# A change to a kernel

A Trainium2 kernel in raw Bass. Each change is traced through the code before it is run; then its result is given, and at the end why.

## The inputs

From the reference program:

~~~python
D_MODEL = 1024
BATCH = 1
SEQ = 1024
DEPTH = 1
CHUNK = 64
Q_BLOCK = 128
MEM_LEN = 256
POOL_WIDTH = D_MODEL
POOL_WINDOWS = (2, 4, 8, 16)
POOL_GROUPS = len(POOL_WINDOWS)
POOL_GROUP_DIM = POOL_WIDTH // POOL_GROUPS
DIFF_HEADS = 8
DIFF_HEAD_DIM = 64
DIFF_WIDTH = DIFF_HEADS * 2 * DIFF_HEAD_DIM
LAMBDA_INIT_BASE = 0.8
LAMBDA_INIT_AMP = 0.6
LAMBDA_INIT_RATE = 0.3
REL_BUCKETS = 32
REL_MAX_DIST = 128
CROSS_HEADS = 4
CROSS_HEAD_DIM = D_MODEL // CROSS_HEADS
D_FF = 4 * D_MODEL
IN_WIDTH = POOL_WIDTH + 3 * DIFF_WIDTH
EPS = 1e-6
NEG_INF = -1e30
kernel_name = "hybrid_pool_diffattn_gated_encoder"
_drawn_inputs = setup_inputs
def setup_inputs(seed: int = 0) -> dict:
    key = jax.random.key(seed)
    ks = jax.random.split(key, 32)
    f32 = jnp.float32
    def nrm(k, shape, fan_in):
        return jax.random.normal(k, shape, f32) * (fan_in ** -0.5)
    def gain(k, shape):
        return 1.0 + 0.05 * jax.random.normal(k, shape, f32)
    L = DEPTH
    return {
        "x": jax.random.normal(ks[0], (BATCH, SEQ, D_MODEL), f32),
        "mem": jax.random.normal(ks[1], (BATCH, MEM_LEN, D_MODEL), f32),
        "norm_mix_g": gain(ks[2], (L, D_MODEL)),
        "w_in": nrm(ks[3], (L, D_MODEL, IN_WIDTH), D_MODEL),
        "w_pool_group": nrm(ks[4], (L, POOL_GROUPS, POOL_GROUP_DIM, POOL_GROUP_DIM), POOL_GROUP_DIM),
        "pool_scale": gain(ks[5], (L, POOL_WIDTH)),
        "w_a_proj": nrm(ks[6], (L, POOL_WIDTH, D_MODEL), POOL_WIDTH),
        "lambda_q1": 0.1 * jax.random.normal(ks[7], (L, DIFF_HEAD_DIM), f32),
        "lambda_k1": 0.1 * jax.random.normal(ks[8], (L, DIFF_HEAD_DIM), f32),
        "lambda_q2": 0.1 * jax.random.normal(ks[9], (L, DIFF_HEAD_DIM), f32),
        "lambda_k2": 0.1 * jax.random.normal(ks[10], (L, DIFF_HEAD_DIM), f32),
        "subln_g": gain(ks[11], (L, 2 * DIFF_HEAD_DIM)),
        "rel_bias": 0.1 * jax.random.normal(ks[12], (REL_BUCKETS, DIFF_HEADS), f32),
        "w_b_proj": nrm(ks[13], (L, DIFF_WIDTH, D_MODEL), DIFF_WIDTH),
        "w_gate": nrm(ks[14], (L, D_MODEL, 2 * D_MODEL), D_MODEL),
        "b_gate": 0.01 * jax.random.normal(ks[15], (L, 2 * D_MODEL), f32),
        "w_out": nrm(ks[16], (L, D_MODEL, D_MODEL), D_MODEL),
        "norm_cross_g": gain(ks[17], (L, D_MODEL)),
        "norm_mem_g": gain(ks[18], (L, D_MODEL)),
        "w_cq": nrm(ks[19], (L, D_MODEL, D_MODEL), D_MODEL),
        "w_ckv": nrm(ks[20], (L, D_MODEL, 2 * D_MODEL), D_MODEL),
        "w_co": nrm(ks[21], (L, D_MODEL, D_MODEL), D_MODEL),
        "norm_mlp_g": gain(ks[22], (L, D_MODEL)),
        "w_ff1": nrm(ks[23], (L, D_MODEL, D_FF), D_MODEL),
        "w_ff2": nrm(ks[24], (L, D_FF, D_MODEL), D_FF),
        "final_norm_g": gain(ks[25], (D_MODEL,)),
    }
def setup_inputs(seed=0):
    import zlib
    import numpy as np
    out = dict(_drawn_inputs(seed))
    spreads = {}
    factors = {'lambda_k1': 200.0,
     'lambda_q2': 8.0,
     'lambda_k2': 8.0,
     'subln_g': 2.698,
     'b_gate': 8.0,
     'norm_cross_g': 8.0,
     'norm_mem_g': 8.0,
     'lambda_q1': 64.0,
     'norm_mlp_g': 6.488}
    for name, (base, spread) in spreads.items():
        noise = np.random.default_rng([zlib.crc32(name.encode()), seed]).standard_normal(out[name].shape)
        drawn = base * np.exp(spread * noise) if base else spread * noise
        out[name] = __import__('jax').numpy.asarray(drawn.astype(out[name].dtype))
    for name, factor in factors.items():
        out[name] = (out[name] * factor).astype(out[name].dtype)
    return out
~~~

## The kernel

This version passes the check below. Parts that the changes do not touch are left out, as marked.

~~~python
from contextlib import ExitStack
import concourse.bass as bass
from concourse import mybir
F32 = mybir.dt.float32
F32R = mybir.dt.float32r
ALU = mybir.AluOpType
ACT = mybir.ActivationFunctionType
AX = mybir.AxisListType
P = 128
S = 1024
D = 1024
KT = D // P
ST = S // P
HALF = 512
HEADS = 8
DH = 64
MEM = 256
CHEADS = 4
CDH = D // CHEADS
CSTEPS = CHEADS * ST // 2
CHUNKS = 4
GROUPS = 4
# ... lines 23 to 26 left out
BL = BW + P
ZP = 16
J_QKV = 0
J_MIXB = J_QKV + 3 * HEADS
J_U = J_MIXB + 2 * KT
J_GRP = J_U + KT
J_MIXA = J_GRP + 2
J_OUT = J_MIXA + 2 * KT
J_CQ = J_OUT + KT
J_CKV = J_CQ + KT
J_CO = J_CKV + 2 * KT
# ... lines 38 to 40 left out
H_U = 2 * J_U
H_GRP = 2 * J_GRP
H_MIXA = H_GRP + 16
H_OUT = H_MIXA + 4 * KT
H_CQ = H_OUT + 2 * KT
H_CKV = H_CQ + 2 * KT
# ... lines 47 to 50 left out
def build(nc, x, mem, norm_mix_g, w_in, w_pool_group, pool_scale, w_a_proj,
# ... lines 52 to 55 left out
    with ctx:
        origin = (nc.sbuf_base + 63) // 64 * 64
        sizes = {}
        def at(name, shape, dt, offset):
            n = 4
            for s in shape[1:]:
                n *= s
            sizes[name] = (offset, offset + n)
            return nc.alloc_sbuf_tensor_at(name, shape, dt, offset=origin + offset)
        K = 1024
        RX, RY, RR, RW, RL = 0, 64 * K, 128 * K, 160 * K, 184 * K
        XH = at("x_hi", [P, KT, S], F32R, RX)
        XL = at("x_lo", [P, KT, S], F32R, RX + 32 * K)
        YH = at("y_hi", [P, KT, S], F32R, RY)
        YL = at("y_lo", [P, KT, S], F32R, RY + 32 * K)
        XN = at("x_natural", [P, ST, D], F32, RR)
        O32 = at("attn_out", [P, HEADS, S], F32, RR)
        M32 = at("gated_sum", [P, KT, S], F32, RR)
        HT = at("residual", [P, KT, S], F32, RR)
        WR = at("w_raw", [P, 2, KT, P], F32, RW)
        WH = at("w_hi", [P, 2, KT, P], F32R, RW + 8 * K)
        WL = at("w_lo", [P, 2, KT, P], F32R, RW + 16 * K)
# ... lines 78 to 84 left out
        IDN = small("ident", [P, P])
        ONES = small("ones", [P, 8])
        CC = small("vectors", [P, 8 * KT + 1])
        GV = CC[:, 0:5 * KT].rearrange("p (i k) -> p i k", k=KT)
        PSC = CC[:, 5 * KT:6 * KT]
        BG = CC[:, 6 * KT:8 * KT]
        GSUB = small("subln", [P, 1])
        SS = small("sum_squares", [P, 8])
        VAR = small("variance", [P, 8])
        SQR = small("root", [P, 8])
        R8 = small("rstd", [P, 8])
        LAM = small("lambda_parts", [P, 8])
# ... lines 97 to 100 left out
        LFREE = o
        QA = at("q_stack", [P, 2, S], F32R, RY)
        KH = at("k_hi_twice", [P, 2, S], F32R, RY + 8 * K)
        KL = at("k_lo_twice", [P, 2, S], F32R, RY + 16 * K)
        ATH = at("probs_t_hi", [P, ST, 2 * P], F32R, RY + 24 * K)
# ... lines 106 to 109 left out
        VL = at("v_lo", [P, ST, P], F32R, LFREE + 8 * K)
        Q32 = at("q_full", [P, S], F32, LFREE)
        K32 = at("k_full", [P, S], F32, LFREE + 4 * K)
        VT = at("v_t", [P, S], F32, LFREE)
# ... lines 114 to 121 left out
        GF = at("first_gates", [P, 2, S], F32, LFREE)
        GT = at("gate_in", [P, 2, HALF], F32, LFREE)
        GS = at("gate", [P, 2, HALF], F32, LFREE + 4 * K)
        AT32 = at("gated_a", [P, 2, HALF], F32, LFREE + 8 * K)
        U32 = at("u_padded", [P, ZP + S], F32, LFREE)
# ... lines 127 to 133 stand in the diff
        CQ32 = at("cq_full", [P, 2, HALF], F32, LFREE)
        MN = at("mem_natural", [P, 2, D], F32, LFREE + 8 * K)
        MSQ = at("mem_squared", [P, D], F32, LFREE + 4 * K)
        MTH = at("mem_t_hi", [P, KT, MEM], F32R, RY)
        MTL = at("mem_t_lo", [P, KT, MEM], F32R, RY + 8 * K)
        CKH = at("ck_hi", [P, KT, MEM], F32R, RY + 16 * K)
        CKL = at("ck_lo", [P, KT, MEM], F32R, RY + 24 * K)
        CVH = at("cv_hi", [P, 2, D], F32R, RY + 32 * K)
        CVL = at("cv_lo", [P, 2, D], F32R, RY + 40 * K)
        CVT = at("cv_t", [P, KT, MEM], F32, RY + 50 * K)
        CP = at("cross_probs", [P, 2, 2 * MEM], F32, RY + 58 * K)
        PTH = at("cross_probs_t_hi", [P, 2, S], F32R, LFREE)
# ... lines 146 to 148 left out
        HG = at("h_gained", [P, KT, S], F32, RY)
# ... lines 150 to 152 left out
        row_scratch = nc.dram_tensor("row_scratch", (HEADS, BL), F32, kind="Internal").ap()
        bias_scratch = nc.dram_tensor("bias_scratch", (HEADS, P * (BL + 1)), F32, kind="Internal").ap()
        def bank(name, n=1):
            return ctx.enter_context(nc.psum_tensor(name, [P, n * 512], F32))
        G = [bank("half0"), bank("half1")]
        SC = bank("score_banks", 2)
# ... lines 159 to 164 stand in the diff
        w_loaded = [sem("w_loaded_even"), sem("w_loaded_odd")]
        w_hi_split = sem("w_hi_split")
        w_split = sem("w_split")
        half_done = sem("half_done")
        half_read = sem("half_read")
# ... lines 170 to 184 left out
        rstd_ready = sem("rstd_ready")
# ... lines 186 to 220 left out
        summed = sem("summed")
        pad_set = sem("pad_set")
        pool_step = sem("pool_step")
        pooled = sem("pooled")
# ... lines 225 to 231 stand in the diff
        acc_zeroed = sem("acc_zeroed")
        h_hi = sem("h_hi")
        h_sq = sem("h_sq")
        h_lo = sem("h_lo")
# ... lines 236 to 238 left out
        mem_loaded = sem("mem_loaded")
        mem_sq = sem("mem_sq")
        mem_scaled = sem("mem_scaled")
# ... lines 242 to 244 left out
        ck_hi = sem("ck_hi")
        cvt_ready = sem("cvt_ready")
        cv_hi = sem("cv_hi")
        cv_lo = sem("cv_lo")
# ... lines 249 to 261 left out
        e_sq = sem("e_sq")
        e_acc = sem("e_acc")
        e_gained = sem("e_gained")
        et_ready = sem("et_ready")
# ... lines 266 to 271 stand in the diff
            return w[:, c0:c0 + P].rearrange("(k p) n -> p k n", p=P)
        w_in_, w_gate_, w_out_, w_a_, w_b_ = w_in[0], w_gate[0], w_out[0], w_a_proj[0], w_b_proj[0]
        w_cq_, w_ckv_, w_co_, w1_, w2_ = w_cq[0], w_ckv[0], w_co[0], w_ff1[0], w_ff2[0]
        def pairs(p):
            return (ST - 1 - p) // 2 + 1
# ... lines 277 to 282 stand in the diff
            for t in range(4):
                sp.dma_start(XN[:, t, :], x_rows[t]).then_inc(x_loaded[t], 16)
            sp.dma_start(IDN[:], identity).then_inc(ident_loaded, 16)
            row = 0
# ... lines 287 to 291 left out
            sp.dma_start(WR[:, 0], cols(w_in_, D)).then_inc(w_loaded[0], 16)
            for t in range(4, ST):
                sp.dma_start(XN[:, t, :], x_rows[t]).then_inc(x_loaded[t], 16)
            sp.dma_start(WR[:, 1], cols(w_in_, 2 * D)).then_inc(w_loaded[1], 16)
# ... lines 296 to 301 left out
            def load_w(src, slot, t=None):
                if t is not None:
                    sp.wait_ge(w_split, t - 1)
# ... lines 305 to 309 left out
            src = row_scratch[0:1, 0:1]
# ... lines 311 to 315 left out
            def bias_view(h, p0, n, width):
                src = bias_scratch[h, P - 1 + BL * p0:P - 1 + BL * p0 + 1]
# ... lines 318 to 321 left out
            def head_loads(h, c, par):
                t = J_QKV + 3 * h
                src = row_scratch[bass.ds(h, 1), 0:1]
# ... lines 325 to 332 left out
                sp.dma_start(BT[64:128, 0:S], bias_at(h, 64, 64, S)).then_inc(bias_loaded, 16)
            def bias_at(h, p0, n, width):
                src = bias_scratch[bass.ds(h, 1), P - 1 + BL * p0:P - 1 + BL * p0 + 1]
# ... lines 336 to 340 left out
            def loop_loads(t0, n, views):
                with sp.Fori(0, n) as i:
                    for s_, v in enumerate(views(i)):
                        load_w(v, s_, t0 + 2 * i + s_)
            def c_at(w, c):
                return w[:, bass.ds(c, P)].rearrange("(k p) n -> p k n", p=P)
            for j in range(2):
                load_w(cols(w_gate_, D + j * P), j, J_MIXB + j)
            for j in range(2):
                load_w(cols(w_b_, j * P), j, J_MIXB + 2 + j)
# ... lines 351 to 362 stand in the diff
            x_cols = x[0].rearrange("(t p) d -> p t d", p=P)
            for j in range(2):
                load_w(cols(w_out_, j * P), j, J_OUT + j)
            for j in range(2):
                sp.wait_ge(summed, 2 * KT)
                sp.dma_start(XC[:, j], x_cols[:, :, j * P:(j + 1) * P]).then_inc(xcol_loaded[j], 16)
            with sp.Fori(1, KT // 2) as i:
                for j in range(2):
                    load_w(c_at(w_out_, i * 2 * P + j * P), j, J_OUT + 2 * i + j)
                    sp.wait_ge(half_done, H_OUT + 4 * i + 2 * j - 2)
                    sp.dma_start(XC[:, j], x_cols[:, :, bass.ds(i * 2 * P + j * P, P)]).then_inc(xcol_loaded[j], 16)
            loop_loads(J_CQ, KT // 2, lambda i: (c_at(w_cq_, i * 2 * P), c_at(w_cq_, i * 2 * P + P)))
            sp.wait_ge(rows_read, 2 * N_CROSS)
            for j in range(2):
                sp.dma_start(MN[:, j, :], mem[0, j * P:(j + 1) * P, :]).then_inc(mem_loaded, 16)
# ... lines 378 to 395 left out
        def _(pool):
            nc.gpsimd.memset(BT[:], 8 * NEG).then_inc(mask_set, 1)
            def split(slot, t, loaded, freed):
                pool.wait_ge(w_loaded[slot], loaded)
                if freed is not None:
                    pool.wait_ge(half_done, freed)
                own_wait(nc.gpsimd.tensor_scalar(WH[:, slot], WR[:, slot], 1.0, 1.0, ALU.mult,
                                                 ALU.mult), mask_set, 1).then_inc(w_hi_split, 1)
                pool.wait_ge(w_hi_split, t + 1)
                nc.gpsimd.tensor_tensor(WL[:, slot], WR[:, slot], WH[:, slot].bitcast(F32),
                                        ALU.subtract).then_inc(w_split, 1)
            def k_hi_copy(h):
                pool.wait_ge(w_split, 3 * h + 3)
                for m in range(2):
# ... lines 410 to 412 left out
                    own_wait(nc.gpsimd.tensor_scalar(KH[rr, m, :], KH[r, m, :].bitcast(F32), 1.0, 1.0, ALU.mult,
                                                     ALU.mult), mask_set, 1).then_inc(k_hi_copied, 1)
# ... lines 415 to 425 left out
            for t in range(3 * (HEADS - 1), 3 * HEADS):
                split(t % 2, t, 16 * (t // 2) + 16, 2 * t - 2)
            k_hi_copy(HEADS - 1)
            with pool.Fori(J_MIXB // 2, J_GRP // 2) as i:
                for j in range(2):
# ... lines 431 to 437 stand in the diff
                with pool.Fori(1, (t1 - t0) // 2) as i:
                    for j in range(2):
# ... lines 440 to 446 stand in the diff
            mm = nc.tensor.matmul
            def job_half(slot, hf, ah, al, ks=range(KT), ready=None, fresh=True):
                r = slice(hf * HALF, (hf + 1) * HALF)
                acc = G[hf][:, :]
                for k in ks:
                    if ready is not None:
                        ready(k)
                    mm(acc, WH[:, slot, k, :], ah[:, k, r], start=fresh and k == 0, stop=False)
                    mm(acc, WH[:, slot, k, :], al[:, k, r], start=False, stop=False)
                    ins = mm(acc, WL[:, slot, k, :], ah[:, k, r], start=False, stop=(k == KT - 1))
                if ks[-1] == KT - 1:
                    ins.then_inc(half_done, 1)
            def start_half(t, H):
                if t is not None:
                    pe.wait_ge(w_split, t + 1)
                if H is not None:
                    pe.wait_ge(half_read, H - 1)
            def job(slot, t, H, ah, al, ready=None):
                for hf in range(2):
                    start_half(t if hf == 0 else None, H + hf)
                    job_half(slot, hf, ah, al, ready=(lambda k, hf=hf: ready(hf, k)) if ready else None)
# ... lines 468 to 478 left out
            def x_transposes(hf, k):
# ... lines 480 to 482 left out
                for t in range(4):
# ... lines 484 to 486 left out
                    ins = nc.tensor.transpose(TB[n % 4][:, t * P:(t + 1) * P],
# ... lines 488 to 491 left out
            def rows(hf, bank=NB):
                for t in range(4):
                    ins = mm(bank[:, t * P:(t + 1) * P], R8[:, 4 * hf + t:4 * hf + t + 1].to_broadcast([P, P]),
                             IDN[:], start=True, stop=True)
                ins.then_inc(rows_ready, 1)
            def stats(sq, t0=0, n=ST):
                for t in range(n):
                    ins = mm(NB[:, t0 + t:t0 + t + 1], sq[:, t * P:(t + 1) * P], ONES[:, 0:1], start=True,
# ... lines 500 to 518 left out
            def v_transposes(h):
                pe.wait_ge(half_read, 6 * h + 6)
                pe.wait_ge(probs_t_read, 8 * h)
                for t in range(ST):
                    ins = nc.tensor.transpose(TP[:, t * P:(t + 1) * P], VT[:, t * P:(t + 1) * P], IDN[:])
                ins.then_inc(vt_ready, 1)
            def scores(h, p, m):
# ... lines 526 to 532 left out
                for c in range(0, kl, HALF):
                    w = min(HALF, kl - c)
                    mm(SC[:, c:c + w], QA[:, m, q * P:(q + 1) * P], KH[:, m, c:c + w], start=True, stop=False)
                    ins = mm(SC[:, c:c + w], QA[:, m, q * P:(q + 1) * P], KL[:, m, c:c + w],
                             start=False, stop=True)
                ins.then_inc(scores_ready, 1)
            def probs_t(h, p):
# ... lines 540 to 543 left out
                for t in range(2 * pairs(p)):
                    ins = nc.tensor.transpose(TP[:, t * P:(t + 1) * P], PM0[:, p % 3, t * P:(t + 1) * P], IDN[:])
                ins.then_inc(probs_t_ready, 1)
            def attend(h, g):
# ... lines 548 to 550 left out
                for t in range(nb):
                    mm(OP[:, 0:2 * P], VH[:, t, :], ATH[:, t, :], start=(t == 0), stop=False)
                    mm(OP[:, 0:2 * P], VH[:, t, :], ATL[:, t, :], start=False, stop=False)
                    ins = mm(OP[:, 0:2 * P], VL[:, t, :], ATH[:, t, :], start=False, stop=(t == nb - 1))
                ins.then_inc(out_ready, 1)
            def piece(par, h, i):
# ... lines 557 to 561 left out
                job_half(slot, hf, XH, XL, ks=[2 * kk, 2 * kk + 1])
            def head_norm(h, hf):
                if hf == 0:
                    pe.wait_ge(rstd_ready, h + 2)
                else:
# ... lines 567 to 573 stand in the diff
                    for _ in range(n):
                        if made < (24 if more else 16):
                            piece(par, h, made)
                            made += 1
                for p in range(ST):
# ... lines 579 to 616 left out
            job(0, J_MIXB + 2, H_MIXB + 4, YH, YL, ready=y_tile_ready)
            job(1, J_MIXB + 3, H_MIXB + 6, YH, YL)
            with pe.Fori(2, KT) as i:
                job(0, i * 2 + J_MIXB, i * 4 + H_MIXB, XH, XL)
                job(1, i * 2 + (J_MIXB + 1), i * 4 + (H_MIXB + 2), YH, YL)
            jobs(J_U, H_U, KT // 2, XH, XL)
            n = H_GRP
# ... lines 624 to 646 stand in the diff
            def out_job(slot, t, H, loaded, ready=None):
                for hf in range(2):
                    start_half(t if hf == 0 else None, H + hf)
                    if hf == 0:
                        pe.wait_ge(xcol_loaded[slot], loaded)
                    for t4 in range(4):
                        mm(G[hf][:, t4 * P:(t4 + 1) * P], XC[:, slot, 4 * hf + t4, :], IDN[:],
# ... lines 654 to 660 stand in the diff
                    out_job(j, i * 2 + (J_OUT + j), i * 4 + (H_OUT + 2 * j), i * 16 + 16)
            def normed_first_job(t, H, norm, rows0, ready, acc_count):
                start_half(t, H)
                job_half(0, 0, YH, YL, ready=lambda k: ready(0, k))
                pe.wait_ge(h_acc, acc_count)
# ... lines 666 to 668 left out
                pe.wait_ge(rstd_ready, norm)
# ... lines 670 to 672 left out
                rows(1)
            normed_first_job(J_CQ, H_CQ, N_CROSS, 2 * N_CROSS - 2, lambda hf, k: pe.wait_ge(h_lo, 2 * k + hf + 1),
                             2 * KT)
            job(1, J_CQ + 1, H_CQ + 2, YH, YL)
            with pe.Fori(1, KT // 2) as i:
# ... lines 678 to 684 stand in the diff
                for t in range(2):
                    ins = nc.tensor.transpose(TB[k % 4][:, t * P:(t + 1) * P], MN[:, t, k * P:(k + 1) * P], IDN[:])
                ins.then_inc(mt_ready, 1)
            def mem_job(slot, t, H, ready=None):
                start_half(t, H)
                for k in range(KT):
                    if ready:
                        ready(k)
                    acc = G[slot][:, 0:MEM]
                    mm(acc, WH[:, slot, k, :], MTH[:, k, :], start=(k == 0), stop=False)
                    mm(acc, WH[:, slot, k, :], MTL[:, k, :], start=False, stop=False)
                    ins = mm(acc, WL[:, slot, k, :], MTH[:, k, :], start=False, stop=(k == KT - 1))
# ... lines 697 to 715 stand in the diff
                    pe.wait_ge(cs_exp, 2 * s - 2)
                for qq in range(2):
                    q = 2 * j + qq
                    acc = SC[:, (s % 2) * HALF + qq * MEM:(s % 2) * HALF + (qq + 1) * MEM]
                    a = slice(q * P, (q + 1) * P)
                    for d in range(2):
                        kk = 2 * c + d
                        mm(acc, XH[:, kk, a], CKH[:, kk, :], start=(d == 0), stop=False)
                        mm(acc, XH[:, kk, a], CKL[:, kk, :], start=False, stop=False)
                        ins = mm(acc, XL[:, kk, a], CKH[:, kk, :], start=False, stop=(d == 1))
# ... lines 726 to 731 stand in the diff
                    for qq in range(2):
                        b = (s % 2) * HALF + t * MEM + qq * P
                        ins = nc.tensor.transpose(TP[:, b:b + P],
                                                  CP[:, s % 2, qq * MEM + t * P:qq * MEM + (t + 1) * P], IDN[:])
                ins.then_inc(cpt_ready, 1)
            def cross_out(v):
                c, hf, dt = v // 4, v // 2 % 2, v % 2
                pe.wait_ge(cpt_lo, 4 * c + 2 * hf + 2)
                pe.wait_ge(half_read, H_CA + v - 1)
                r = slice(hf * HALF, (hf + 1) * HALF)
                cc = slice((2 * c + dt) * P, (2 * c + dt + 1) * P)
                for t in range(2):
                    mm(G[v % 2][:, :], CVH[:, t, cc], PTH[:, t, r], start=(t == 0), stop=False)
                    mm(G[v % 2][:, :], CVH[:, t, cc], PTL[:, t, r], start=False, stop=False)
                    ins = mm(G[v % 2][:, :], CVL[:, t, cc], PTH[:, t, r], start=False, stop=(t == 1))
# ... lines 747 to 753 stand in the diff
                if 0 < s <= CSTEPS:
                    cross_probs_t(s - 1)
                if s >= 3:
                    cross_out(s - 3)
            jobs(J_CO, H_CO, KT // 2, XH, XL,
                 first=lambda hf, k: pe.wait_ge(half_read, H_CA + 4 * (k // 2) + 2 * hf + k % 2 + 1))
            normed_first_job(J_MLP, H_MLP, N_CROSS + 2, 2 * N_CROSS,
# ... lines 761 to 765 left out
            def down(c):
                t0 = J_MLP + KT
                h0 = H_MLP + 2 * KT
                job(0, c * 16 + t0, c * 32 + h0, XH, XL,
                    ready=lambda hf, k: pe.wait_ge(f_lo, c * 16 + (2 * k + hf + 1)))
# ... lines 771 to 785 left out
            for t in range(ST):
# ... lines 787 to 790 left out
                for k in range(KT):
                    ins = nc.tensor.transpose(b[:, k * P:(k + 1) * P], HG[:, k, t * P:(t + 1) * P], IDN[:])
                ins.then_inc(et_ready, 1)
        @block.scalar
        def _(act):
            A = nc.scalar.activation
            def root(norm):
                act.wait_ge(var_ready, norm)
                A(SQR[:], VAR[:], ACT.Sqrt).then_inc(root_ready, 1)
            for hf in range(2):
# ... lines 801 to 809 left out
                for k in range(KT):
                    act.wait_ge(xt_ready, 8 * hf + k + 1)
                    A(XH[:, k, hf * HALF:(hf + 1) * HALF], TB[k % 4], ACT.Copy,
                      scale=GV[:, 0, k:k + 1]).then_inc(xt_hi, 1)
# ... lines 814 to 878 left out
            for i in range(2):
                for hf in range(2):
                    act.wait_ge(half_read, H_MIXB + 2 * i + hf + 1)
                    g = GF[:, 1 - i, hf * HALF:(hf + 1) * HALF]
                    A(g, g, ACT.Sigmoid, bias=BG[:, KT + i:KT + i + 1]).then_inc(gate_done, 1)
            for hf in range(2):
                for k in range(KT):
# ... lines 886 to 888 left out
                    A(YH[:, k, hf * HALF:(hf + 1) * HALF], O32[:, k, hf * HALF:(hf + 1) * HALF],
                      ACT.Copy).then_inc(y_hi, 1)
            def gates(n, H, bias0):
                for hf in range(2):
                    act.wait_ge(half_read, H + hf + 1)
                    own_wait(A(GS[:, hf, :], GT[:, hf, :], ACT.Sigmoid, bias=BG[:, bass.ds(n + bias0, 1)]),
# ... lines 895 to 934 stand in the diff
                    nc.scalar.copy(CVH[:, t, r * HALF:(r + 1) * HALF],
                                   TP[:, t * HALF:(t + 1) * HALF]).then_inc(cv_hi, 1)
            def cross_probs_hi(s):
                c, j = divmod(s, 4)
                act.wait_ge(cpt_ready, s + 1)
                if c:
                    act.wait_ge(half_done, H_CA + 4 * (c - 1) + 2 * (j // 2) + 2)
                b = (s % 2) * HALF
                nc.scalar.copy(PTH[:, :, j * 2 * P:(j + 1) * 2 * P],
                               TP[:, b:b + HALF].rearrange("p (t c) -> p t c", t=2)).then_inc(cpt_hi, 1)
            for s in range(CSTEPS + 3):
                if 0 < s <= CSTEPS:
                    cross_probs_hi(s - 1)
                if s < CSTEPS:
# ... lines 949 to 951 left out
                    for qq in range(2):
                        b = (s % 2) * HALF + qq * MEM
                        A(CP[:, s % 2, qq * MEM:(qq + 1) * MEM], SC[:, b:b + MEM], ACT.Exp,
                          scale=CDH ** -0.5, bias=NM[:, s % 2, qq:qq + 1],
                          accum_out=LS[:, s % 2, qq:qq + 1]).then_inc(cs_exp, 1)
# ... lines 957 to 991 left out
        def _(dve):
            V = nc.vector
            steps = [0]
            def rstd(norm, src, count=None):
                V.tensor_scalar(VAR[:], src, 1.0 / count, EPS, ALU.mult, ALU.add).then_inc(var_ready, 1)
                dve.wait_ge(root_ready, norm)
                V.reciprocal(R8[:], SQR[:]).then_inc(rstd_ready, 1)
# ... lines 999 to 1037 left out
            def take(dst, hf, H):
                dve.wait_ge(half_done, H + hf + 1)
                V.tensor_tensor(dst, G[hf][:, :], RB[:, hf * HALF:(hf + 1) * HALF], ALU.mult).then_inc(half_read, 1)
# ... lines 1041 to 1182 left out
            def los(dst_h, dst_l, src, hi_sem, hi0, lo_sem):
                for hf in range(2):
                    for k in range(KT):
                        r = slice(hf * HALF, (hf + 1) * HALF)
                        dve.wait_ge(hi_sem, hi0 + 8 * hf + k + 1)
                        V.tensor_tensor(dst_l[:, k, r], src[:, k, r], dst_h[:, k, r].bitcast(F32),
                                        ALU.subtract).then_inc(lo_sem, 1)
            los(YH, YL, O32, y_hi, 0, y_lo)
            dve.wait_ge(y_lo, 2 * KT)
            for i in range(2):
                for hf in range(2):
                    n = 2 * i + hf
                    dve.wait_ge(gate_done, n + 1)
                    dve.wait_ge(half_done, H_MIXB + 4 + n + 1)
                    V.tensor_tensor(M32[:, i, hf * HALF:(hf + 1) * HALF], G[hf][:, :],
                                    GF[:, 1 - i, hf * HALF:(hf + 1) * HALF], ALU.mult).then_inc(half_read, 1)
            dve.wait_ge(half_read, H_MIXB + 8)
            with dve.Fori(2, KT) as i:
# ... lines 1201 to 1203 left out
                for hf in range(2):
                    dve.wait_ge(gate_done, i * 2 + hf + 1)
                    dve.wait_ge(half_done, i * 4 + (H_MIXB + 3 + hf))
                    V.tensor_tensor(M32[:, bass.ds(i, 1), hf * HALF:(hf + 1) * HALF], G[hf][:, :], GS[:, hf, :],
                                    ALU.mult).then_inc(half_read, 1)
            dve.wait_ge(half_read, H_U)
            for b in (U32, WA, WB):
# ... lines 1211 to 1221 stand in the diff
                    w = 1 << e
                    if stepn:
                        dve.wait_ge(pool_step, stepn)
                    V.tensor_tensor(dst[:, ZP:ZP + S], src[:, ZP:ZP + S], src[:, ZP - w:ZP + S - w],
                                    ALU.add).then_inc(pool_step, 1)
                    stepn += 1
                    src = dst
                w = 2 << g
                dve.wait_ge(pool_step, stepn)
# ... lines 1231 to 1263 stand in the diff
                    dve.wait_ge(half_done, i * 4 + (H_MIXA + 3 + hf))
                    dve.wait_ge(summed, i * 2 + hf)
# ... lines 1266 to 1273 stand in the diff
            def h_parts(i, n, hf, gain):
                r = slice(hf * HALF, (hf + 1) * HALF)
                dve.wait_ge(h_hi, i + 1)
                V.scalar_tensor_tensor(out=YL[:, n, r], in0=HT[:, n, r], scalar=GV[:, gain, n:n + 1],
                                       in1=YH[:, n, r].bitcast(F32), op0=ALU.mult,
                                       op1=ALU.subtract).then_inc(h_lo, 1)
# ... lines 1280 to 1282 left out
            for n in range(KT):
                for hf in range(2):
                    dve.wait_ge(half_done, H_OUT + 2 * n + hf + 1)
                    V.tensor_copy(HT[:, n, hf * HALF:(hf + 1) * HALF], G[hf][:, :]).then_inc(half_read, 1)
                    dve.wait_ge(half_read, H_OUT + 2 * n + hf + 1)
                    h_parts(2 * n + hf, n, hf, 1)
            dve.wait_ge(stats_ready, 2 * HEADS + 1)
            rstd(N_CROSS, NB[:, 0:8], D)
# ... lines 1291 to 1296 stand in the diff
                    take(CQ32[:, hf, :], hf, H_CQ + 2 * n)
                    dve.wait_ge(cq_hi, 2 * n + hf + 1)
# ... lines 1299 to 1321 stand in the diff
                    c = slice(r_ * HALF, (r_ + 1) * HALF)
                    V.tensor_tensor(CVL[:, t, c], TP[:, t * HALF:(t + 1) * HALF], CVH[:, t, c].bitcast(F32),
                                    ALU.subtract).then_inc(cv_lo, 1)
            def cross_max(s):
# ... lines 1326 to 1330 left out
                V.tensor_scalar(NM[:, s % 2, :], CMX[:, s % 2, :], -(CDH ** -0.5), None,
                                ALU.mult).then_inc(cs_neg, 1)
            def cross_norm(s):
# ... lines 1334 to 1336 left out
                for qq in range(2):
                    p = CP[:, s % 2, qq * MEM:(qq + 1) * MEM]
                    V.tensor_scalar(p, p, RL2[:, s % 2, qq:qq + 1], None, ALU.mult).then_inc(cp_ready, 1)
# ... lines 1340 to 1430 left out
N_CROSS = 2 + HEADS
def residual_static(act, A, nc, n, H, gain, c0, HT, YH, GV, SQ, half_read, h_hi, h_acc, h_sq):
    for hf in range(2):
# ... lines 1434 to 1463 left out
~~~

## The check

Each version is built for the chip and then run in the instruction-level simulator with its race detector on. The run must end, and the outputs must be finite and agree with the reference within bounds. A version can fail by a data race, a semaphore race, a deadlock, NaN or inf, wrong values, a read of memory that it has not written, or a refusal by the build. The simulator fills memory that was never written with NaN and refuses most reads of bytes that still belong to an earlier tile.

## Change 1, to the kernel above

~~~diff
--- before.py
+++ after.py
@@ -127,7 +127,6 @@
         WA = at("window_a", [P, ZP + S], F32, LFREE + 4 * K + 64)
         WB = at("window_b", [P, ZP + S], F32, LFREE + 8 * K + 128)
         PL = at("pooled", [P, S], F32, LFREE + 12 * K + 192)
-        YG = at("pool_mapped", [P, 2, S], F32, LFREE)
         XC = at("x_columns", [P, 2, ST, P], F32, LFREE)
         SQ = at("h_squared", [P, 2, HALF], F32, LFREE + 8 * K)
         ACC = at("sum_of_squares", [P, S], F32, LFREE + 12 * K)
@@ -159,6 +158,7 @@
         TP = bank("transpose_banks", 2)
         OP = bank("out_bank")
         NB = bank("stats_bank")
+        GB = [G[0][:, :], G[1][:, :], SC[:, 0:HALF], SC[:, HALF:S]]
         TB = [TP[:, 0:HALF], TP[:, HALF:S], SC[:, 0:HALF], SC[:, HALF:S]]
         def sem(name):
             return ctx.enter_context(nc.semaphore(name))
@@ -225,7 +225,6 @@
         pool_hi = sem("pool_hi")
         pool_lo = sem("pool_lo")
         yg_hi = sem("yg_hi")
-        yg_lo = sem("yg_lo")
         m_hi = sem("m_hi")
         m_lo = sem("m_lo")
         xcol_loaded = [sem("xcol_loaded_even"), sem("xcol_loaded_odd")]
@@ -266,6 +265,7 @@
         et_read = sem("et_read")
         et_read2 = sem("et_read2")
         out_stored = [sem("out_stored_even"), sem("out_stored_odd")]
+        GROUP_LOADS = 48
         N_VEC = 8
         N_CONST = 5
         def cols(w, c0):
@@ -277,6 +277,7 @@
         def block_scores(p, m):
             return PM0[:, p % 3, :] if m == 0 else PM1[:, p % 2, :]
         block = ctx.enter_context(nc.Block())
+        M_ORDER = [(hf, k) for hf in range(2) for k in range(KT - 1)] + [(0, KT - 1), (1, KT - 1)]
         @block.sync
         def _(sp):
             x_rows = x[0].rearrange("(t p) d -> t p d", p=P)
@@ -351,12 +352,12 @@
             with sp.Fori(2, KT) as i:
                 load_w(c_at(w_gate_, (i + KT) * P), 0, J_MIXB + 2 * i)
                 load_w(c_at(w_b_, i * P), 1, J_MIXB + 2 * i + 1)
-            loop_loads(J_U, KT // 2, lambda i: (c_at(w_in_, i * 2 * P), c_at(w_in_, i * 2 * P + P)))
+            loop_loads(J_U, KT // 2, lambda i: (c_at(w_in_, i * (-2 * P) + (D - P)), c_at(w_in_, i * (-2 * P) + (D - 2 * P))))
             for j in range(2):
                 sp.wait_ge(w_split, J_GRP + j - 1)
                 for gl in range(2):
                     for kt in range(2):
-                        src = w_pool_group[0, 2 * j + gl, kt * P:(kt + 1) * P, :]
+                        src = w_pool_group[0, GROUPS - 1 - 2 * j - gl, kt * P:(kt + 1) * P, :]
                         dst = WR[:, j, 4 * gl + 2 * kt:4 * gl + 2 * kt + 2, :].rearrange("p b n -> p (b n)")
                         sp.dma_start(dst, src).then_inc(w_loaded[j], 16)
             loop_loads(J_MIXA, KT, lambda i: (c_at(w_gate_, i * P), c_at(w_a_, i * P)))
@@ -431,7 +432,7 @@
                     split(j, 2 * i + j, 16 * i + 16, 4 * i + 2 * j - 2)
             for j in range(2):
                 split(j, J_GRP + j, 16 * (J_GRP // 2) + 64, H_GRP - 2 + 2 * j)
-            extra = 48
+            extra = GROUP_LOADS
             def splits(t0, t1, h0, per_job, first2):
                 for j in range(2):
                     split(j, t0 + j, 16 * (t0 // 2) + 16 + extra, first2[j])
@@ -440,7 +441,9 @@
                         split(j, t0 + 2 * i + j, i * 16 + (16 * (t0 // 2) + 16 + extra),
                               h0 + per_job * (2 * i + j - 1))
             splits(J_MIXA, J_CKV, H_MIXA, 2, (H_GRP + 8, H_GRP + 16))
-            splits(J_CKV, J_CO, H_CKV, 1, (H_CKV - 2, H_CKV))
+            for j in range(2):
+                split(j, J_CKV + j, 16 * (J_CKV // 2) + 16 + extra, H_CKV - 2 + 2 * j)
+            pool.wait_ge(w_split, J_CO)
             splits(J_CO, J_END, H_CO, 2, (H_CKV + 2 * KT - 1, H_CKV + 2 * KT))
         @block.tensor
         def _(pe):
@@ -567,7 +570,7 @@
                     pe.wait_ge(rows_read, 2 * h + 3)
                 rows(hf)
             def head(h, par, first=False, more=True):
-                split = ((1, 2), (2, 1), (2, 1)) + ((1, 1),) * 4 + ((1, 0),) if more else ((1, 1),) * 6 + ((0, 0),) * 2
+                split = ((1, 2), (2, 1), (2, 1)) + ((1, 1),) * 3 + ((1, 0),) * 2 if more else ((1, 1),) * 6 + ((0, 0),) * 2
                 made = 0
                 def fill(n):
                     nonlocal made
@@ -624,23 +627,24 @@
             for j in range(2):
                 pe.wait_ge(w_split, J_GRP + j + 1)
                 for gl in range(2):
-                    g = 2 * j + gl
-                    pe.wait_ge(pool_lo, 2 * g + 2)
-                    for nt in range(2):
-                        for hf in range(2):
+                    g = GROUPS - 1 - 2 * j - gl
+                    pe.wait_ge(pool_lo, KT - 2 * g)
+                    for i in range(4):
+                        hf, nt = divmod(i, 2)
+                        if n < H_GRP + 2:
                             pe.wait_ge(half_read, n - 1)
-                            r = slice(hf * HALF, (hf + 1) * HALF)
-                            for kt in range(2):
-                                b = 4 * gl + 2 * kt + nt
-                                mm(G[hf][:, :], WH[:, j, b, :], YH[:, 2 * g + kt, r], start=(kt == 0), stop=False)
-                                mm(G[hf][:, :], WH[:, j, b, :], YL[:, 2 * g + kt, r], start=False, stop=False)
-                                ins = mm(G[hf][:, :], WL[:, j, b, :], YH[:, 2 * g + kt, r], start=False,
-                                         stop=(kt == 1))
-                            ins.then_inc(half_done, 1)
-                            n += 1
+                        elif n >= H_GRP + 4:
+                            pe.wait_ge(half_read, n - 3)
+                        r = slice(hf * HALF, (hf + 1) * HALF)
+                        for kt in range(2):
+                            b = 4 * gl + 2 * kt + nt
+                            mm(GB[i], WH[:, j, b, :], YH[:, 2 * g + kt, r], start=(kt == 0), stop=False)
+                            mm(GB[i], WH[:, j, b, :], YL[:, 2 * g + kt, r], start=False, stop=False)
+                            ins = mm(GB[i], WL[:, j, b, :], YH[:, 2 * g + kt, r], start=False, stop=(kt == 1))
+                        ins.then_inc(half_done, 1)
+                        n += 1
             job(0, J_MIXA, H_MIXA, XH, XL)
-            job(1, J_MIXA + 1, H_MIXA + 2, YH, YL,
-                ready=lambda hf, k: pe.wait_ge(yg_lo, k + 1))
+            job(1, J_MIXA + 1, H_MIXA + 2, YH, YL)
             with pe.Fori(1, KT) as i:
                 job(0, i * 2 + J_MIXA, i * 4 + H_MIXA, XH, XL)
                 job(1, i * 2 + (J_MIXA + 1), i * 4 + (H_MIXA + 2), YH, YL)
@@ -654,7 +658,7 @@
                            start=(t4 == 0), stop=False)
                     job_half(slot, hf, XH, XL, fresh=False,
                              ready=(lambda k, hf=hf: ready(hf, k)) if ready else None)
-            out_job(0, J_OUT, H_OUT, 16, ready=lambda hf, k: pe.wait_ge(m_lo, 8 * hf + k + 1))
+            out_job(0, J_OUT, H_OUT, 16, ready=lambda hf, k: pe.wait_ge(m_lo, M_ORDER.index((hf, k)) + 1))
             out_job(1, J_OUT + 1, H_OUT + 2, 16)
             with pe.Fori(1, KT // 2) as i:
                 for j in range(2):
@@ -678,7 +682,6 @@
                 for j in range(2):
                     job(j, i * 2 + (J_CQ + j), i * 4 + (H_CQ + 2 * j), YH, YL)
             pe.wait_ge(mem_scaled, 2)
-            pe.wait_ge(half_done, H_CKV)
             for k in range(KT):
                 if k >= 4:
                     pe.wait_ge(mt_lo, k - 3)
@@ -697,19 +700,23 @@
                 ins.then_inc(half_done, 1)
             mem_job(0, J_CKV, H_CKV, ready=lambda k: pe.wait_ge(mt_lo, k + 1))
             mem_job(1, J_CKV + 1, H_CKV + 1)
-            with pe.Fori(1, KT) as i:
+            def cv_transposes(r):
+                pe.wait_ge(half_read, H_CKV + KT + 4 * r + 4)
+                if r:
+                    pe.wait_ge(cv_lo, 2)
+                for k in range(4 * r, 4 * r + 4):
+                    for t in range(2):
+                        c = t * HALF + (k % 4) * P
+                        ins = nc.tensor.transpose(TP[:, c:c + P], CVT[:, k, t * P:(t + 1) * P], IDN[:])
+                ins.then_inc(cvt_ready, 1)
+            with pe.Fori(1, KT - 1) as i:
                 for j in range(2):
                     mem_job(j, i * 2 + (J_CKV + j), i * 2 + (H_CKV + j))
-            for k in range(KT):
-                if k == 0:
-                    pe.wait_ge(half_read, H_CKV + 2 * KT)
-                if k % 4 == 0 and k:
-                    pe.wait_ge(cv_lo, 2)
-                for t in range(2):
-                    c = t * HALF + (k % 4) * P
-                    ins = nc.tensor.transpose(TP[:, c:c + P], CVT[:, k, t * P:(t + 1) * P], IDN[:])
-                if k % 4 == 3:
-                    ins.then_inc(cvt_ready, 1)
+            for j in range(2):
+                mem_job(j, J_CO - 2 + j, H_CKV + 2 * KT - 2 + j)
+                if j == 0:
+                    cv_transposes(0)
+            cv_transposes(1)
             def cross_scores(s):
                 c, j = divmod(s, 4)
                 if s >= 2:
@@ -726,6 +733,8 @@
                 ins.then_inc(cs_ready, 1)
             def cross_probs_t(s):
                 pe.wait_ge(cp_ready, 2 * s + 2)
+                if s == 0:
+                    pe.wait_ge(cv_lo, 4)
                 if s >= 2:
                     pe.wait_ge(cpt_lo, s - 1)
                 for t in range(2):
@@ -747,7 +756,6 @@
                 ins.then_inc(half_done, 1)
             pe.wait_ge(half_read, H_CKV + KT)
             pe.wait_ge(cq_lo, 2 * KT)
-            pe.wait_ge(cv_lo, 4)
             for s in range(CSTEPS + 3):
                 if s < CSTEPS:
                     cross_scores(s)
@@ -895,40 +903,50 @@
                              x_sq, ST).then_inc(gate_done, 1)
             with act.Fori(2, KT) as i:
                 gates(i, i * 4 + H_MIXB, KT)
-            for k in range(KT):
-                act.wait_ge(pooled, k + 1)
+            for n, k in enumerate(reversed(range(KT))):
+                act.wait_ge(pooled, n + 1)
                 A(YH[:, k, :], PL[:], ACT.Copy).then_inc(pool_hi, 1)
-            for g in range(GROUPS):
-                act.wait_ge(half_read, H_GRP + 4 * g + 4)
-                for nt in range(2):
-                    A(YH[:, 2 * g + nt, :], YG[:, nt, :], ACT.Copy).then_inc(yg_hi, 1)
+            for n in range(4 * GROUPS):
+                g = GROUPS - 1 - n // 4
+                hf, nt = divmod(n % 4, 2)
+                act.wait_ge(half_done, H_GRP + (n | 1) + 1)
+                A(YH[:, 2 * g + nt, hf * HALF:(hf + 1) * HALF], GB[n % 4], ACT.Copy,
+                  scale=PSC[:, 2 * g + nt:2 * g + nt + 1]).then_inc(yg_hi, 1)
             with act.Fori(0, KT) as i:
                 gates(i, i * 4 + H_MIXA, 0)
-            for hf in range(2):
-                for k in range(KT):
-                    act.wait_ge(summed, 2 * KT)
-                    A(XH[:, k, hf * HALF:(hf + 1) * HALF], M32[:, k, hf * HALF:(hf + 1) * HALF],
-                      ACT.Copy).then_inc(m_hi, 1)
+            act.wait_ge(half_done, H_OUT - 2)
+            for hf, k in M_ORDER:
+                act.wait_ge(summed, 2 * k + hf + 1)
+                A(XH[:, k, hf * HALF:(hf + 1) * HALF], M32[:, k, hf * HALF:(hf + 1) * HALF],
+                  ACT.Copy).then_inc(m_hi, 1)
             for n in range(KT):
                 residual_static(act, A, nc, n, H_OUT + 2 * n, 1, 2 * n, HT, YH, GV, SQ, half_read, h_hi, h_acc, h_sq)
             root(N_CROSS)
             for n in range(KT):
+                if n == KT // 2:
+                    for t in range(2):
+                        act.wait_ge(mem_loaded, 32)
+                        if t:
+                            act.wait_ge(mem_sq, t)
+                        A(MSQ[:], MN[:, t, :], ACT.Square, accum_out=SS[:, t:t + 1]).then_inc(mem_sq, 1)
+                if n == KT // 2 + 1:
+                    root(N_CROSS + 1)
                 for hf in range(2):
                     act.wait_ge(half_read, H_CQ + 2 * n + hf + 1)
                     A(XH[:, n, hf * HALF:(hf + 1) * HALF], CQ32[:, hf, :], ACT.Copy).then_inc(cq_hi, 1)
-            for t in range(2):
-                act.wait_ge(mem_loaded, 32)
-                act.wait_ge(half_read, H_CKV)
-                if t:
-                    act.wait_ge(mem_sq, t)
-                A(MSQ[:], MN[:, t, :], ACT.Square, accum_out=SS[:, t:t + 1]).then_inc(mem_sq, 1)
-            root(N_CROSS + 1)
+            act.wait_ge(half_done, H_CKV)
             for k in range(KT):
                 act.wait_ge(mt_ready, k + 1)
                 A(MTH[:, k, :], TB[k % 4][:, 0:MEM], ACT.Copy, scale=GV[:, 2, k:k + 1]).then_inc(mt_hi, 1)
-            for k in range(KT):
+            for k in range(2 * KT):
                 act.wait_ge(half_done, H_CKV + k + 1)
-                A(CKH[:, k, :], G[k % 2][:, 0:MEM], ACT.Copy).then_inc(ck_hi, 1)
+                if k < 2 * KT - 2:
+                    t = J_CKV + k + 2
+                    act.wait_ge(w_loaded[t % 2], 16 * (t // 2) + 16 + GROUP_LOADS)
+                    act.wait_ge(w_split, t)
+                    A(WH[:, t % 2], WR[:, t % 2], ACT.Copy).then_inc(w_hi_split, 1)
+                if k < KT:
+                    A(CKH[:, k, :], G[k % 2][:, 0:MEM], ACT.Copy).then_inc(ck_hi, 1)
             for r in range(2):
                 act.wait_ge(cvt_ready, r + 1)
                 for t in range(2):
@@ -1211,11 +1229,11 @@
                 V.memset(b[:, 0:ZP], 0.0).then_inc(pad_set, 1)
             dve.wait_ge(pad_set, 3)
             stepn = 0
-            for k in range(KT):
+            for n, k in enumerate(reversed(range(KT))):
                 g = k // 2
                 for hf in range(2):
-                    take(U32[:, ZP + hf * HALF:ZP + (hf + 1) * HALF], hf, H_U + 2 * k)
-                dve.wait_ge(half_read, H_U + 2 * k + 2)
+                    take(U32[:, ZP + hf * HALF:ZP + (hf + 1) * HALF], hf, H_U + 2 * n)
+                dve.wait_ge(half_read, H_U + 2 * n + 2)
                 src = U32
                 for e in range(g + 1):
                     dst = (WA, WB)[e % 2]
@@ -1231,33 +1249,26 @@
                 V.tensor_tensor(src[:, ZP:ZP + 16], src[:, ZP:ZP + 16], FIX[:, g, :], ALU.mult).then_inc(pool_step, 1)
                 stepn += 1
                 dve.wait_ge(pool_step, stepn)
-                if k:
-                    dve.wait_ge(pool_lo, k)
+                if n:
+                    dve.wait_ge(pool_lo, n)
                 V.scalar_tensor_tensor(out=PL[:], in0=src[:, ZP:ZP + S], scalar=1.0 / w, in1=U32[:, ZP:ZP + S],
                                        op0=ALU.mult, op1=ALU.subtract).then_inc(pooled, 1)
-                dve.wait_ge(pool_hi, k + 1)
+                dve.wait_ge(pool_hi, n + 1)
                 V.tensor_tensor(YL[:, k, :], PL[:], YH[:, k, :].bitcast(F32), ALU.subtract).then_inc(pool_lo, 1)
             dve.wait_ge(pool_lo, KT)
-            n = H_GRP
-            for g in range(GROUPS):
-                if g:
-                    dve.wait_ge(yg_lo, 2 * g)
-                for nt in range(2):
-                    for hf in range(2):
-                        dve.wait_ge(half_done, n + 1)
-                        V.tensor_scalar(YG[:, nt, hf * HALF:(hf + 1) * HALF], G[hf][:, :],
-                                        PSC[:, 2 * g + nt:2 * g + nt + 1], None, ALU.mult).then_inc(half_read, 1)
-                        n += 1
-                for nt in range(2):
-                    k = 2 * g + nt
-                    dve.wait_ge(yg_hi, k + 1)
-                    V.tensor_tensor(YL[:, k, :], YG[:, nt, :], YH[:, k, :].bitcast(F32),
-                                    ALU.subtract).then_inc(yg_lo, 1)
-            dve.wait_ge(yg_lo, KT)
-            with dve.Fori(0, KT) as i:
+            for n in range(4 * GROUPS):
+                g = GROUPS - 1 - n // 4
+                hf, nt = divmod(n % 4, 2)
+                k, r = 2 * g + nt, slice(hf * HALF, (hf + 1) * HALF)
+                dve.wait_ge(yg_hi, n + 1)
+                V.scalar_tensor_tensor(out=YL[:, k, r], in0=GB[n % 4], scalar=PSC[:, k:k + 1],
+                                       in1=YH[:, k, r].bitcast(F32), op0=ALU.mult,
+                                       op1=ALU.subtract).then_inc(half_read, 1)
+            def take_gates(i):
                 for hf in range(2):
                     dve.wait_ge(gate_done, i * 2 + (2 * KT + hf))
                     take(GT[:, hf, :], hf, i * 4 + H_MIXA)
+            def add_gated(i):
                 for hf in range(2):
                     m_ = M32[:, bass.ds(i, 1), hf * HALF:(hf + 1) * HALF]
                     dve.wait_ge(gate_done, i * 2 + (2 * KT + hf + 1))
@@ -1266,8 +1277,20 @@
                     V.tensor_tensor(AT32[:, hf, :], G[hf][:, :], GS[:, hf, :], ALU.mult).then_inc(half_read, 1)
                     dve.wait_ge(half_read, i * 4 + (H_MIXA + 3 + hf))
                     V.tensor_tensor(m_, m_, AT32[:, hf, :], ALU.add).then_inc(summed, 1)
-            dve.wait_ge(summed, 2 * KT)
-            los(XH, XL, M32, m_hi, 0, m_lo)
+            def m_lo_part(n):
+                hf, k = M_ORDER[n]
+                r = slice(hf * HALF, (hf + 1) * HALF)
+                dve.wait_ge(m_hi, n + 1)
+                V.tensor_tensor(XL[:, k, r], M32[:, k, r], XH[:, k, r].bitcast(F32), ALU.subtract).then_inc(m_lo, 1)
+            with dve.Fori(0, KT - 1) as i:
+                take_gates(i)
+                add_gated(i)
+            take_gates(KT - 1)
+            for n in range(2 * KT - 2):
+                m_lo_part(n)
+            add_gated(KT - 1)
+            for n in range(2 * KT - 2, 2 * KT):
+                m_lo_part(n)
             V.memset(ACC[:], 0.0).then_inc(acc_zeroed, 1)
             dve.wait_ge(acc_zeroed, 1)
             dve.wait_ge(m_lo, 2 * KT)
@@ -1291,6 +1314,13 @@
             rows(N_CROSS)
             dve.wait_ge(rows_read, 2 * N_CROSS)
             for n in range(KT):
+                if n == KT // 2 + 1:
+                    dve.wait_ge(mem_sq, 2)
+                    rstd(N_CROSS + 1, SS[:], D)
+                    dve.wait_ge(rstd_ready, N_CROSS + 1)
+                    for t in range(2):
+                        V.tensor_scalar(MN[:, t, :], MN[:, t, :], R8[:, t:t + 1], None,
+                                        ALU.mult).then_inc(mem_scaled, 1)
                 for hf in range(2):
                     if n:
                         dve.wait_ge(cq_lo, 2 * n + hf - 1)
@@ -1299,23 +1329,24 @@
                     r = slice(hf * HALF, (hf + 1) * HALF)
                     V.tensor_tensor(XL[:, n, r], CQ32[:, hf, :], XH[:, n, r].bitcast(F32),
                                     ALU.subtract).then_inc(cq_lo, 1)
-            dve.wait_ge(mem_sq, 2)
-            rstd(N_CROSS + 1, SS[:], D)
-            dve.wait_ge(rstd_ready, N_CROSS + 1)
-            for t in range(2):
-                V.tensor_scalar(MN[:, t, :], MN[:, t, :], R8[:, t:t + 1], None, ALU.mult).then_inc(mem_scaled, 1)
             for k in range(KT):
                 dve.wait_ge(mt_hi, k + 1)
                 V.scalar_tensor_tensor(out=MTL[:, k, :], in0=TB[k % 4][:, 0:MEM], scalar=GV[:, 2, k:k + 1],
                                        in1=MTH[:, k, :].bitcast(F32), op0=ALU.mult,
                                        op1=ALU.subtract).then_inc(mt_lo, 1)
-            for k in range(KT):
-                dve.wait_ge(ck_hi, k + 1)
-                V.tensor_tensor(CKL[:, k, :], G[k % 2][:, 0:MEM], CKH[:, k, :].bitcast(F32),
-                                ALU.subtract).then_inc(half_read, 1)
-            for k in range(KT):
-                dve.wait_ge(half_done, H_CKV + KT + k + 1)
-                V.tensor_copy(CVT[:, k, :], G[k % 2][:, 0:MEM]).then_inc(half_read, 1)
+            for k in range(2 * KT):
+                if k >= KT:
+                    dve.wait_ge(half_done, H_CKV + k + 1)
+                    V.tensor_copy(CVT[:, k - KT, :], G[k % 2][:, 0:MEM]).then_inc(half_read, 1)
+                if k < 2 * KT - 2:
+                    t = J_CKV + k + 2
+                    dve.wait_ge(w_hi_split, t + 1)
+                    V.tensor_tensor(WL[:, t % 2], WR[:, t % 2], WH[:, t % 2].bitcast(F32),
+                                    ALU.subtract).then_inc(w_split, 1)
+                if k < KT:
+                    dve.wait_ge(ck_hi, k + 1)
+                    V.tensor_tensor(CKL[:, k, :], G[k % 2][:, 0:MEM], CKH[:, k, :].bitcast(F32),
+                                    ALU.subtract).then_inc(half_read, 1)
             for r_ in range(2):
                 for t in range(2):
                     dve.wait_ge(cv_hi, 2 * r_ + t + 1)
~~~

### Trace

1. Hunks in order.
 - YG is dropped; GB = [G0, G1, SC low, SC high] is added.
 - `yg_lo` is dropped; GROUP_LOADS = 48 and M_ORDER are added.
 - U weight columns are loaded in reverse, and pool-group weights in reverse.
 - Pool splits only J_CKV and J_CKV+1, then waits `w_split` J_CO.
 - `head` gets a new piece schedule.
 - Group matmuls rotate over GB; ready waits on the second MIXA job and `out_job` change.
 - A PE wait before the memory transposes goes; the cv transposes are pulled forward; the `cv_lo` wait moves.
 - ACT: reversed pooling, scaled copies from GB, M_ORDER copies, memory square and root inside the CQ loop, WH copies for CKV.
 - DVE: the mirror of all these.

 Constants: J_MIXB 24, J_U 40, J_GRP 48, J_MIXA 50, J_OUT 66, J_CQ 74, J_CKV 82, J_CO 98; H_U 80, H_GRP 96, H_MIXA 112, H_OUT 144, H_CQ 160, H_CKV 176.

2. Reversed U. `i * (-2 * P) + (D - P)` gives 896, 640, 384, 128; the partner gives 768, 512, 256, 0. Job n therefore yields tile k = 7-n. DVE takes `H_U + 2 * n`, which agrees. FIX, 1/w and g follow k. All addresses lie in 0..1023. A negative register factor is new, and nothing printed shows it refused.

3. Pool counts. PE for g = 3 waits `pool_lo` KT-6 = 2, that is tiles 7 and 6, the first two made. g = 0 waits 8. SP loads group `GROUPS - 1 - 2 * j - gl` into the block where PE uses the same g. Counts and weights match.

4. Group banks. n = 96 and 97 wait `half_read` 95 and 96, the last U reads. n = 98 and 99 carry no wait: can the SC banks still be in use? Their prior readers belong to attention, and the U takes follow attention on DVE; PE has seen 96 by then. n = 100 waits 97, the read of n = 96, in the same bank G0. n = 111 waits 108, the read of n = 107 in the same SC half. PE never writes a bank still being read, so the PSUM collision rule in the Trainium skill's page on PSUM is respected. ACT on bank n+1 and DVE on bank n are different banks.

5. In-place YH. ACT at n = 0 overwrites YH[:, 6, half 0], which jobs 96 and 97 both read through kt. `H_GRP + (n | 1) + 1` = 98 covers both. n = 2 waits 100. DVE writes YL only after `yg_hi` n+1, so it inherits that order. MATMULs complete in program order (Trainium skill, TensorE page). In the DVE operation, in0 is PSUM, in1 is SBUF and PSC is a pointer scalar: one PSUM tensor, which is legal.

6. Dropped `yg_lo` readiness. The second MIXA job starts at H = 114 with `half_read` ≥ 113. The 16 group increments reach 112 only when all YL is written, and DVE saw all 16 `yg_hi`. YH and YL are complete. Slot release: `H_GRP + 8` and `H_GRP + 16` still match eight jobs per j.

7. MIXA tail. Does ACT overwrite XH while gate jobs read it? The last XH reader is i = 7, job 0, halves 140 and 141, so `half_done` 142 = `H_OUT - 2`. XH and XL are free. DVE runs i = 0..6, then `take_gates(7)`, then 14 low parts whose `m_hi` need `summed` at most 14, already reached. PE's last YH job needs `half_read` 141 and 142, given by `take_gates(7)`. `add_gated(7)` then waits 143 and 144 and raises `summed` to 16; ACT's last two wait 15 and 16. No cycle. `out_job` for (0,7) waits 15 and for (1,0) waits 8, by the index. XC loads wait `summed` 16, so GT and GS are dead.

8. Head schedule. There are eight entries, 3+3+2. Cumulative pieces were 3, 6, 9, 11, 13, 15, 17, 18 and become 3, 6, 9, 11, 13, 15, 16, 17. Each half is four pieces. Piece 16, which ends the fourth half, stays in the first slot of p = 6; only the first piece of the fifth half moves later, so no `half_done` moves inside the loop. Whether the remaining seven are issued after it is in lines left out.

9. Memory norm inside CQ. ACT blocks at n = 4 on `mem_loaded`. SP reaches MN after loading t = 81, which needs `w_split` 80. Splitting tile 79 needs `half_done` 112+2*28 = 168, and PE for that needs `half_read` 166, i.e. DVE through n = 2. ACT has finished n = 3, so no cycle. MSQ occupies LFREE+4K..8K and CQ32 is 4 KiB at LFREE; the XC there was consumed before CQ. At n = 5 ACT waits `var_ready`, while DVE's n = 5 needs `cq_hi` only through n = 4: satisfied. R8's earlier row use is closed by `rows_read`; `take` reads RB. MN is scaled after `mem_sq` 2.

10. Memory transposes. PE no longer waits `half_done` H_CKV, but it writes only TB, all of whose readers are finished. MTH lies over YH, which CQ reads; `act.wait_ge(half_done, H_CKV)` now guards that, and MTL follows `mt_hi`.

11. CKV splits. Pool finishes 82 and 83, so both split counters reach 84. ACT at k = 0: `half_done` 177 frees slot 0, `w_loaded[0]` 16*42+64, `w_split` 84; `w_hi_split` becomes 85. DVE waits 85 and makes `w_split` 85. At k = 1 ACT waits 85, so increments from Pool, ACT and DVE form one chain. The last is k = 13, t = 97, giving 98. Pool's wait on J_CO = 98 precedes its next increment. Could two engines' increments meet one wait? Each value has one producer because of those waits.

12. CKV progress. Job 2 needs `w_split` 85 and `half_read` 177. ACT does the split, then CKH[0]; DVE does WL, then CKL[0]. Neither needs job 2. At k = 8, DVE copies CVT, then waits `w_hi_split` 93, which ACT raises after `half_done` 185 and `w_split` 92, made at DVE k = 7. The last trips k = 14 and 15 make no split. No deadlock. SP's load 86 waits `w_split` 85, after both reads of WR slot 0. That the unseen CKV loads use `load_w` with t is left out.

13. cv transposes. Round 0 waits `half_read` 188: CVT 0..3 written. TP was last read under `mt_lo`, already waited on. Job 15 needs nothing from ACT's cv copies, so ACT reaches them after `half_done` 192. Round 1 waits 192 and `cv_lo` 2, so TP has been read by both engines. `cross_scores` uses only SC, XH, XL, CKH and CKL, covered by `half_read` and `cq_lo`. `cross_probs_t(0)` waits `cv_lo` 4 before writing TP, and `cross_out` follows it.

14. Result. No printed line yields a race, a cycle or a stale read. The riskiest new access is the split of WH and WL by ACT and DVE with counters shared with Pool; `act.wait_ge(w_split, t)` together with `pool.wait_ge(w_split, J_CO)` closes it. The residue is the unseen remainder of `head` and the negative register factor. The forecast is a pass.

Verdict before the run: it passes the check (chance of passing: 83 in 100).

### Result

The version passed the check.

## Why change 1 passed

A near version failed with a semaphore race:

~~~text
SemaphoreRace: Activation (I-6711) increments semaphore 102:w_hi_split from 84 to 85 and is not ordered after Pool (I-872)'s wait for it >= 84, which can be met by Pool (I-870) (incremented it to 84) and also by this update: on hardware the wait may pass after either.
~~~

From that version to this one:

~~~diff
--- before.py
+++ after.py
@@ -444,4 +444,5 @@
             for j in range(2):
                 split(j, J_CKV + j, 16 * (J_CKV // 2) + 16 + extra, H_CKV - 2 + 2 * j)
+            pool.wait_ge(w_split, J_CO)
             splits(J_CO, J_END, H_CO, 2, (H_CKV + 2 * KT - 1, H_CKV + 2 * KT))
         @block.tensor
@@ -943,4 +944,5 @@
                     t = J_CKV + k + 2
                     act.wait_ge(w_loaded[t % 2], 16 * (t // 2) + 16 + GROUP_LOADS)
+                    act.wait_ge(w_split, t)
                     A(WH[:, t % 2], WR[:, t % 2], ACT.Copy).then_inc(w_hi_split, 1)
                 if k < KT:
~~~

The most exposed place is the CKV weight split. Pool makes tiles 82 and 83, then ACT writes WH and DVE writes WL for tiles 84 to 97, all on the counters `w_hi_split` and `w_split`. The rule comes from the message: an increment must be ordered after an earlier wait that it could also satisfy, or after the increments that this wait counted.

Pool raises `w_hi_split` to 84 for tile 83 and then executes `pool.wait_ge(w_hi_split, t + 1)`, which is >= 84. ACT's first increment takes the counter from 84 to 85. Without `act.wait_ge(w_split, t)`, nothing orders it after Pool's wait or after Pool's increment to 84 that the wait counted, which is the reported pair. With t = 84, ACT proceeds only when `w_split` is 84, and Pool raises that with the `tensor_tensor` issued after its wait. Each later trip is chained likewise: DVE waits `w_hi_split` t + 1, raises `w_split`, and ACT waits for that.

`pool.wait_ge(w_split, J_CO)` does the same at the other end: Pool's next increments come after DVE has made 98. The message does not name a pair there. Neither line was removed alone (not run). The earlier kernel had no such exposure because Pool did all the splits printed.

On a chip. No chip run of this version is shown, and a pass in the simulator leaves that open.

The trace in hindsight. The forecast was right. Step 11 decided it: "w_split 84" before ACT's increment to 85, and 98 before Pool's next. One statement is false, without effect on the verdict: step 8 says that only the first piece of the fifth half moves later, but its own totals after p = 7, 18 before and 17 now, show that the second piece moves too, out of the loop. That half ends at piece 20, so it is still true that no `half_done` moves inside the loop. The pass settles, for the simulator, the negative factor in `i * (-2 * P) + (D - P)` (step 2), the seven remaining pieces after the new schedule (step 8) and the CKV loads (step 12), all of which rested on left-out lines or a guess. Step 4's claim about the earlier SC readers also rested partly on attention code left out.

To carry over. When a change hands a shared counter from one engine to another and back, check at each handover that the new engine's first increment is ordered after every earlier wait on that counter which it could also meet, or after the increments that such a wait counted.
